# A change to a kernel

A Trainium2 kernel in Tile. Each change is traced through the code before it is run; then its result is given, and at the end why.

## The inputs

From the reference program:

~~~python
D_MODEL = 2048
BATCH = 1
SEQ = 256
DEPTH = 1
ATTN_WIDTH = D_MODEL // 2
RWKV_WIDTH = D_MODEL - ATTN_WIDTH
ATTN_HEAD_DIM = 64
ATTN_HEADS = ATTN_WIDTH // (2 * ATTN_HEAD_DIM)
RWKV_HEAD_SIZE = 64
RWKV_HEADS = RWKV_WIDTH // RWKV_HEAD_SIZE
DECAY_LORA = 64
ICLR_LORA = 64
GATE_LORA = 160
D_FF = 5632
Q_BLOCK = 128
LN_EPS = 1e-5
ATTN_NORM_EPS = 1e-5
GN_EPS = 64e-5
ATTN_COLS = 3 * ATTN_WIDTH
RWKV_COLS = 3 * RWKV_WIDTH + DECAY_LORA + ICLR_LORA + GATE_LORA
IN_COLS = ATTN_COLS + RWKV_COLS
kernel_name = "hymba_diffattn_rwkv7_macaron_deepnorm"
~~~

The reference program's inputs, by name, type and shape:

~~~text
x: float32 [1, 256, 2048]
ffn1_w_gate: float32 [1, 2048, 5632]
ffn1_w_up: float32 [1, 2048, 5632]
ffn1_w_down: float32 [1, 5632, 2048]
ln1_g: float32 [1, 2048]
ln1_b: float32 [1, 2048]
w_in: float32 [1, 2048, 6432]
lambda_q1: float32 [1, 64]
lambda_k1: float32 [1, 64]
lambda_q2: float32 [1, 64]
lambda_k2: float32 [1, 64]
attn_norm_g: float32 [1, 128]
rwkv_mu: float32 [1, 3360]
rwkv_w0: float32 [1, 1024]
rwkv_w2: float32 [1, 64, 1024]
rwkv_a0: float32 [1, 1024]
rwkv_a2: float32 [1, 64, 1024]
rwkv_g2: float32 [1, 160, 1024]
rwkv_k_k: float32 [1, 1024]
rwkv_k_a: float32 [1, 1024]
rwkv_r_k: float32 [1, 16, 64]
rwkv_gn_g: float32 [1, 1024]
rwkv_gn_b: float32 [1, 1024]
w_out: float32 [1, 2048, 2048]
ln2_g: float32 [1, 2048]
ln2_b: float32 [1, 2048]
ffn2_w_gate: float32 [1, 2048, 5632]
ffn2_w_up: float32 [1, 2048, 5632]
ffn2_w_down: float32 [1, 5632, 2048]
ln3_g: float32 [1, 2048]
ln3_b: float32 [1, 2048]
~~~

## The kernel

This version passes the check below. Parts that the changes do not touch are left out, as marked.

~~~python
import math
from contextlib import ExitStack
import numpy as np
import concourse.bass as bass
import concourse.tile as tile
from concourse import mybir
from concourse.masks import make_identity
F32 = mybir.dt.float32
F32R = mybir.dt.float32r
AF = mybir.ActivationFunctionType
ALU = mybir.AluOpType
AX = mybir.AxisListType
P = 128
D = 2048
S = 256
DFF = 5632
NB = 512
AW = 1024
NH = 8
ALPHA = 2.0 ** 0.25
LN_EPS = 1e-5
ATTN_EPS = 1e-5
GN_EPS = 64e-5
LAMBDA_INIT = 0.8 - 0.6 * math.exp(-0.3 * 0)
LDEC = math.exp(-0.5)
SCALE = 64 ** -0.5
LAG = {"ffn": 4, "mix": 2}
NW = {"ffn": 7, "mix": 5}
NRAW = 3
NACC = {"ffn": 6, "mix": 3}
BANKS = {"tr": ("at", 2), "sm": ("sm", 2), "pr": ("pr", 1), "at": ("at", 2)}
BG = 1.6
AT = 0.5
def build(tc, A, out):
    nc = tc.nc
    ctx = ExitStack()
    cp = ctx.enter_context(tc.tile_pool(name="cp", bufs=1))
    sp = ctx.enter_context(tc.tile_pool(name="sp", bufs=2))
    hp = ctx.enter_context(tc.tile_pool(name="hp", bufs=1))
    xp = ctx.enter_context(tc.tile_pool(name="xp", bufs=1))
    wp = ctx.enter_context(tc.tile_pool(name="wp", bufs=1))
    dp = ctx.enter_context(tc.tile_pool(name="dp", bufs=1, space=bass.MemoryType.DRAM))
    pa = ctx.enter_context(tc.tile_pool(name="pa", bufs=1, space=bass.MemoryType.PSUM))
    hp.tile([P, 4 * (S + 2)], F32, tag="H3", name="h3")
    HT = {"lw": "H0", "T1": "H1", "T2": "H2", "k": "H4"}
    uid = [0]
    def nm(s):
        uid[0] += 1
        return f"{s}_{uid[0]}"
    V, SC, G, T = nc.vector, nc.scalar, nc.gpsimd, nc.tensor
    ident = cp.tile([P, P], F32, tag="ident", name="ident")
    make_identity(nc, ident)
    neghalf = cp.tile([P, 1], F32, tag="neghalf", name="neghalf")
    V.memset(neghalf, -0.5)
    xs = [dp.tile([P, D], F32, tag=f"xs{t}", name=f"xs{t}") for t in range(2)]
# ... lines 56 to 58 left out
    def fill(n=1):
        for f in late[:n]:
            f()
        del late[:n]
    def transpose_split(src, tt, q, store, on_dve=False, put_off=False):
        tr = tr_bank[-1](True)
        for j in range(4):
            T.transpose(tr[:, j, :], src[:, j * P:(j + 1) * P], ident)
        split(tr, store, tt, q, on_dve, put_off)
    def split(src, store, tt, q, on_dve=False, put_off=False):
        hi = xp.tile([P, 4, P], F32R, tag=f"xh{tt}{q}", name=nm("xh"))
        lo = xp.tile([P, 4, P], F32R, tag=f"xl{tt}{q}", name=nm("xl"))
        (V.tensor_copy if on_dve else SC.copy)(out=hi, in_=src)
        late.append(lambda: V.tensor_tensor(out=lo, in0=src, in1=hi.bitcast(F32), op=ALU.subtract))
        if not put_off:
            fill(len(late))
        store[(tt, q)] = (hi, lo)
    def x_lhs(tt, k):
        hi, lo = xT[(tt, k // 4)]
        return hi[:, k % 4, :], lo[:, k % 4, :]
    class Stream:
        def __init__(self):
            self.pend = []
            self.tail = []
            self.roles = None
            self.behind = []
            self.acc = {}
            self.bg = []
            self.credit = {}
            self.hooks = {}
            self.step = 0
            self.slot = 0
        def phase(self, name, pool, banks=None):
            assert not self.pend
            self.name, self.pool, self.banks, self.slot, self.rot = name, pool, banks, 0, 0
            self.buffers(NW[name], LAG[name])
        def buffers(self, nw, lag):
            self.nw, self.lag = nw, lag
            self.slot = self.slot % nw
        def bank(self, i=None):
            if i is None:
                i = self.rot
                self.rot = (i + 1) % NACC[self.name]
            return (pa if i < 3 else self.banks).tile([P, NB], F32, tag=f"acc{i}", name=nm("acc"))
        def load(self, src, r0, c0, w=NB, g=2, n=2):
            pool, tag, bufs = (self.pool, "r4", 4) if n == 4 else (wp, "raw", NRAW)
            raw = pool.tile([P, n, NB], F32, tag=tag, name=nm("raw"), bufs=bufs)
            for k in range(0, n, g):
                self.loaded = nc.sync.dma_start(out=raw[:, k:k + g, :w], in_=src[(r0 + k) * P:(r0 + k + g) * P, c0:c0 + w].rearrange("(k p) n -> p k n", p=P)).ins
            return raw
        def halves(self, raw, w=NB, g=2):
            i = self.slot
            self.slot = (i + 1) % self.nw
            pool = wp if i < NW["mix"] else self.pool
            wh, wl = (pool.tile([P, 2, NB], F32R, tag=f"{t}{i}", name=nm(t)) for t in ("wh", "wl"))
            for k in range(0, 2, g):
                c = slice(k, k + g)
                SC.copy(out=wh[:, c, :w], in_=raw[:, c, :w])
                after = self.behind.pop(0) if self.behind else None
                with tc.issue_after(after) if after is not None else ExitStack():
                    self.cut = V.tensor_tensor(out=wl[:, c, :w], in0=raw[:, c, :w], in1=wh[:, c, :w].bitcast(F32), op=ALU.subtract).ins
            return wh, wl
        def product(self, acc, lhs, wh, wl, first, last, w=NB):
            a = acc[:, :w]
            for j in range(2):
                hi, lo = lhs(j)
                T.matmul(a, hi, wh[:, j, :w], start=first and j == 0, stop=False, skip_group_check=True)
                T.matmul(a, hi, wl[:, j, :w], start=False, stop=False, skip_group_check=True)
                i = T.matmul(a, lo, wh[:, j, :w], start=False, stop=last and j == 1, skip_group_check=True)
            return i.ins
        def mm(self, st, tt):
            blk, ki, wh, wl = st
            ks = blk["ks"]
            if ki == 0:
                self.acc[tt] = self.bank()
            last = ki + 2 == len(ks)
            self.product(self.acc[tt], lambda j: blk["lhs"](tt, ks[ki + j][1]), wh, wl, ki == 0, last, blk["w"])
            if last:
                blk["done"](tt, self.acc[tt])
        def block(self, src, c0, w, ks, lhs, done):
            blk = dict(ks=ks, w=w, lhs=lhs, done=done)
            for ki in range(0, len(ks), 2):
                for f in self.hooks.get(self.step, ()):
                    f()
                self.step += 1
                g = 1 if self.step == 1 else 2
                raw = self.load(src, ks[ki][0], c0, w, g)
                st = (blk, ki) + self.halves(raw, w, g)
                if ki == 10:
                    self.mark = self.cut
                self.mm(st, 0)
                self.pend.append(st)
                while len(self.pend) > max(0, min(self.lag, self.step // 4 - 1)):
                    self.mm(self.pend.pop(0), 1)
                self.run_bg()
        def later(self, src, c0, ks, lhs, banks, done, first):
            def step(r, k):
                h = self.halves(self.load(src, r, c0))
                def use(t):
                    self.product(banks[t], lambda j: lhs(t, k + j), *h, first and k == ks[0][1], k == ks[-2][1])
                    if k == ks[-2][1]:
                        done(t, banks[t])
                return use
            self.tail = [lambda r=r, k=k: step(r, k) for r, k in ks[::2]]
        def put_off(self, src, c0, ks, lhs, done):
            i = self.rot
            self.later(src, c0, ks, lhs, [self.bank(), self.bank()], done, True)
            self.rot = (i + 2) % NACC["ffn"]
        def late(self, n):
            for i in range(n):
                use = self.tail.pop(0)()
                for t in range(2):
                    use(t)
        def two_blocks(self, cols, ks, x, comb, done, strict=False):
            assert not self.pend
            self.buffers(NW["ffn"], LAG["ffn"])
            (s0, c0), (s1, c1) = cols
            if self.roles is None:
                self.roles = [(self.rot + i) % NACC["ffn"] for i in range(6)]
            else:
                a, z, u, w, v, s = self.roles
                self.roles = [s, z, a, w, u, v]
            a, z, u, w = (self.bank(i) for i in self.roles[:4])
            row = ks[0][0]
            def own(src, k, c):
                return self.load(src, row + k, c, n=4)
            def minus(out, x, y):
                V.tensor_tensor(out=out, in0=x, in1=y, op=ALU.subtract)
            def seven(acc, lhs, raw, first=False, last=False):
                for i in range(2):
                    self.product(acc, lambda j: lhs(2 * i + j), *self.halves(raw[:, 2 * i:2 * i + 2]), first and i == 0, last and i == 1)
            def whole(t, k):
                return lambda j: x(t, k + j)
            n = len(self.tail) // 4
            with tc.issue_after(self.loaded) if strict else ExitStack():
                r11 = own(s0, 0, c0)
            seven(a, whole(0, 0), r11, True)
            SC.copy(out=u, in_=a)
            self.late(n)
            with tc.issue_after(self.loaded) if strict else ExitStack():
                r12 = own(s1, 0, c1)
            minus(r11, r12, r11)
            seven(z, comb(0), r11, True, True)
            s5 = self.pool.tile([P, NB], F32, tag="s5", name=nm("s5"))
            SC.copy(out=s5, in_=z)
            self.late(n)
            with tc.issue_after(self.loaded) if strict else ExitStack():
                r22 = own(s1, 4, c1)
            minus(r11, r22, r11)
            seven(u, comb(1), r11)
            SC.copy(out=w, in_=u)
            self.late(n)
            minus(r12, r22, r12)
            V.tensor_tensor(out=u, in0=u, in1=s5, op=ALU.add)
            self.late(len(self.tail))
            seven(w, comb(2), r12)
            v = self.bank(self.roles[4])
            V.tensor_tensor(out=v, in0=w, in1=s5, op=ALU.add)
            with tc.issue_after(self.loaded) if strict else ExitStack():
                r21 = own(s0, 4, c0)
            seven(a, whole(0, 4), r21)
            self.later(s0, c0, ks[8:], x, (a, w), lambda t, acc: done(0, t, acc), False)
            n = len(self.tail) // 4
            self.late(n)
            seven(u, comb(3), r22)
            self.late(n)
            minus(r11, r21, r11)
            seven(w, whole(1, 4), r11)
            self.late(len(self.tail))
            self.later(s1, c1, ks[8:], x, (u, v), lambda t, acc: done(1, t, acc), False)
        def flush(self, lag=0):
            uses = []
            while self.tail:
                uses.append(self.tail.pop(0)())
                uses[-1](0)
                if len(uses) > lag:
                    uses.pop(0)(1)
            for use in uses:
                use(1)
            self.rot, self.roles = (self.roles[5] if self.roles else self.rot), None
            while self.pend:
                self.mm(self.pend.pop(0), 1)
        def spawn(self, gen, rate):
            self.bg.append(gen)
            self.credit[gen] = [0.0, rate]
        def run_bg(self):
            for g in list(self.bg):
                c = self.credit[g]
                c[0] = min(c[0], 0.0) + c[1]
                while c[0] > 0 and g in self.bg:
                    try:
                        cost = next(g)
                    except StopIteration:
                        self.bg.remove(g)
                        break
                    if cost is None:
                        break
                    c[0] -= cost
        def advance(self, g):
            try:
                return next(g) is not None
            except StopIteration:
                self.bg.remove(g)
                return True
        def drain(self, gens):
            while any(g in self.bg for g in gens):
                if not any([self.advance(g) for g in gens if g in self.bg]):
                    assert any([self.advance(g) for g in self.bg if g not in gens])
    stream = Stream()
    KX = [(k, k) for k in range(16)]
    def ln_stats(tt, y, acc, st, n):
        V.tensor_tensor(out=y, in0=y, in1=acc, op=ALU.add)
        fill(tt)
        V.bn_stats(out=st[:, n, :], in_=y)
        fill(tt)
    def ln_tail(tt, y, st, gt, bt, last):
        mv = sp.tile([P, 2], F32, tag="mv", name=nm("mv"))
        V.bn_aggr(out=mv, in_=st)
        ve = sp.tile([P, 1], F32, tag="ve", name=nm("ve"))
        V.tensor_scalar(out=ve, in0=mv[:, 1:2], scalar1=LN_EPS, scalar2=None, op0=ALU.add)
        rs = sp.tile([P, 1], F32, tag="rs", name=nm("rs"))
        G.tensor_tensor(out=rs, in0=ve, in1=neghalf, op=ALU.pow)
        fill(tt)
        def center(q):
            V.scalar_tensor_tensor(out=y[q], in0=y[q], scalar=mv[:, 0:1], in1=gt[q], op0=ALU.subtract, op1=ALU.mult)
            fill(tt)
        center(0)
        center(1)
        for q in range(4):
            c = slice(q * NB, (q + 1) * NB)
            yq = y[q]
            i = V.scalar_tensor_tensor(out=yq, in0=yq, scalar=rs, in1=bt[q], op0=ALU.mult, op1=ALU.add)
            if q < 2:
                with tc.issue_after(i.ins):
                    center(q + 2)
            if last:
                nc.sync.dma_start(out=out[tt * P:(tt + 1) * P, c], in_=yq)
            else:
                transpose_split(yq, tt, q, xT, put_off=tt == 0)
                nc.scalar.dma_start(out=xs[tt][:, c], in_=yq)
        if tt == 0 and not last:
            stream.behind = [None] * 2 + [i.ins] * 5
    def load_gb(pool, g, b, tg, tb):
        gt = hp.tile([P, D], F32, tag=tg, name=nm("lng"))
        bt = pool.tile([P, D], F32, tag=tb, name=nm("lnb"))
        nc.gpsimd.dma_start(out=gt, in_=g.to_broadcast([P, D]))
        nc.gpsimd.dma_start(out=bt, in_=b.to_broadcast([P, D]))
        return [[t[:, q * NB:(q + 1) * NB] for q in range(4)] for t in (gt, bt)]
    def load_gb_over_x(g, b):
        gb = [[], []]
        for q in range(4):
            for i, (t, a) in enumerate((("xh", g), ("xl", b))):
                o = xp.tile([P, NB], F32, tag=f"{t}1{q}", name=nm("lngb"))
                nc.gpsimd.dma_start(out=o, in_=a[:, q * NB:(q + 1) * NB].to_broadcast([P, NB]))
                gb[i].append(o)
        return gb
    def ffn(fp, wg, wu, wd, lg, lb, res, last, extra=None):
        y = []
        st = [sp.tile([P, 4, 6], F32, tag=f"st{t}", name=nm("st"), bufs=1) for t in range(2)]
        gb = []
        sd = dp.tile([4, 2, P, 4, P], F32R, tag="sd", name=nm("sd"))
        j0 = 0
        S = {}
        def combinations(x, tmp, after=None):
            def add(out, x, y, op=ALU.add):
                x, y = (a if a.dtype == F32 else a.bitcast(F32) for a in (x, y))
                V.tensor_tensor(out=out, in0=x, in1=y, op=op)
            def cut(x, i):
                hi, lo = s_tiles(i)
                SC.copy(out=hi, in_=x)
                add(lo, x, hi, ALU.subtract)
            (h11, l11), (h12, l12), (h21, l21), (h22, l22) = (x[(t, q)] for t in range(2) for q in range(2))
            t0, t1, t2, t3 = tmp
            with tc.issue_after(after) if after is not None else ExitStack():
                add(t0, h21, l21)
                add(t1, h22, l22)
                add(t2, t0, t1)
                add(t1, h11, l11)
                add(t0, t1, t0, ALU.subtract)
                add(t1, t2, t1, ALU.subtract)
                add(t3, h12, l12)
                add(t3, t3, t1, ALU.subtract)
                for i, t in enumerate((t2, t1, t0, t3)):
                    cut(t, i)
        def s_tiles(i):
            n = ("s1h", "s1l", "s2h", "s2l", "xh10", "xl10", "s4h", "s4l")[2 * i:2 * i + 2]
            S[i] = [(xp if i == 2 else fp).tile([P, 4, P], F32R, tag=t, name=nm("s")) for t in n]
            return S[i]
        def comb(i):
            return lambda j: (S[i][0][:, j, :], S[i][1][:, j, :])
        def y_parts():
            t = fp.tile([P, 4, 4, P], F32, tag="y0", name=nm("xs"))
            return [t[:, i] for i in range(4)]
        def x_parts():
            return [xp.tile([P, 4, P], F32, tag=f"{t}0{q}", name=nm("xs")) for q in range(2) for t in ("xh", "xl")]
        for half, nj in enumerate((6, 5)):
            hT = {}
            sg = {}
            def gate_done(tt, acc):
                s = fp.tile([P, NB], F32, tag="sg", name=nm("sg"), bufs=2)
                SC.activation(out=s, in_=acc, func=AF.Silu)
                sg[tt] = s
            def up_done(tt, acc, j):
# ... lines 362 to 366 left out
                if j < 3:
                    if tt == 0:
                        hT[j] = hp.tile([P, 4, 4, P], F32R, tag=f"J{j}", name=nm("hh"))
                    hi, lo = hT[j][:, 2 * tt], hT[j][:, 2 * tt + 1]
                else:
                    n = 3 * tt + j - 3
                    o = 8 if n == 3 else 0
                    hl = hp.tile([P, o + 8 * P], F32R, tag=f"H{n}", name=nm("hh"))
                    hi, lo = [hl[:, o + c:o + c + NB].rearrange("p (a b) -> p a b", a=4) for c in (0, NB)]
                SC.copy(out=hi, in_=tr)
                V.tensor_tensor(out=lo, in0=tr, in1=hi.bitcast(F32), op=ALU.subtract)
                hT[(tt, j)] = (hi, lo)
            for j in range(nj):
                c0 = (j0 + j) * NB
                up = lambda tt, acc, j=j, f=up_done: f(tt, acc, j)
                if j0 + j == 0:
                    stream.buffers(NW["ffn"], NW["ffn"] - 1)
                    stream.block(wg, c0, NB, KX, x_lhs, gate_done)
                    combinations(xT, y_parts(), stream.mark)
                    for i in range(4):
                        for k in range(2):
                            nc.gpsimd.dma_start(out=sd[i, k], in_=S[i][k])
                    stream.flush()
                    stream.put_off(wu, c0, KX, x_lhs, up)
                else:
                    if half == 1 and j == 0:
                        for i in range(4):
                            for k, t in enumerate(s_tiles(i)):
                                nc.gpsimd.dma_start(out=t, in_=sd[i, k])
                    stream.two_blocks(((wg, c0), (wu, c0)), KX, x_lhs, comb, lambda i, tt, acc, f=(gate_done, up): f[i](tt, acc), j0 + j == 1)
            def h_lhs(tt, k, hT=hT):
                hi, lo = hT[(tt, k // 4)]
                return hi[:, k % 4, :], lo[:, k % 4, :]
            combinations(hT, (y_parts, x_parts)[half]())
            if half == 0:
                y.extend(fp.tile([P, D], F32, tag=f"y{t}", name=nm("y")) for t in range(2))
            if half == 0 and extra is not None:
                extra(hT[(0, 0)][0][:, 0, 0:1].bitcast(F32))
            def down_done(tt, acc, n, half=half, hT=hT, gb=gb):
                c = slice(n * NB, (n + 1) * NB)
                if half == 0:
                    rc = fp.tile([P, NB], F32, tag="sg", name=nm("rc"), bufs=2)
                    G.tensor_copy(out=rc[:, 0:1], in_=hT[(0, 0)][0][:, 0, 0:1].bitcast(F32))
                    nc.scalar.dma_start(out=rc, in_=res[tt][:, c])
                    V.scalar_tensor_tensor(out=y[tt][:, c], in0=rc, scalar=ALPHA, in1=acc, op0=ALU.mult, op1=ALU.add)
                else:
                    ln_stats(tt, y[tt][:, c], acc, st[tt], n)
                    if n == 3:
                        ln_tail(tt, [y[tt][:, i * NB:(i + 1) * NB] for i in range(4)], st[tt], gb[0], gb[1], last)
            ks = [(j0 * 4 + k, k) for k in range(nj * 4)]
            for n in (0, 2):
                stream.two_blocks(((wd, n * NB), (wd, (n + 1) * NB)), ks, h_lhs, comb, lambda i, tt, acc, n=n, f=down_done: f(tt, acc, n + i))
            if half == 1:
                gb.extend(load_gb_over_x(lg, lb))
                stream.flush(NW["ffn"] - 1)
            j0 += nj
    def mixer_consts(fp, after):
        sc = sp.tile([P, 1], F32, tag="sc", name="sc", bufs=1)
        with tc.issue_after(G.tensor_copy(out=sc, in_=after).ins):
            return mixer_tables(fp)
    def mixer_tables(fp):
        c = {}
        misc = fp.tile([P, 4 * NB], F32, tag="r4", name="misc", bufs=4)
        vr = misc[:96, 0:P]
        V.memset(vr, 0.0)
        def rows(r, ap):
            n = ap.shape[-1] // P
            nc.gpsimd.dma_start(out=vr[r:r + n, :], in_=ap.rearrange("(r c) -> r c", c=P))
        mu = A["rwkv_mu"][0]
        rows(0, mu[0:3072])
        for i, k in enumerate(("rwkv_w0", "rwkv_a0", "rwkv_k_k", "rwkv_k_a")):
            rows(24 + 8 * i, A[k][0])
        nc.gpsimd.dma_start(out=vr[56:64, :], in_=A["rwkv_r_k"][0].rearrange("(r e) n -> r (e n)", e=2))
        rows(64, A["rwkv_gn_g"][0])
        rows(72, A["rwkv_gn_b"][0])
        rows(80, mu[3072:3328])
        nc.gpsimd.dma_start(out=vr[82:83, 0:32], in_=mu[3328:3360].rearrange("(r c) -> r c", r=1))
        rows(83, A["attn_norm_g"][0])
        vt = tr_bank[-1]()
        T.transpose(vt[:, 0, :96], vr, ident[:96, :96])
        vB = cp.tile([P, 96], F32, tag="vB", name="vB")
        V.tensor_copy(out=vB, in_=vt[:, 0, :96])
        om = cp.tile([P, 83], F32, tag="om", name="om")
        V.tensor_scalar(out=om, in0=vB[:, 0:83], scalar1=-1.0, scalar2=1.0, op0=ALU.mult, op1=ALU.add)
        c["om"] = om
        ge = cp.tile([P, 1], F32, tag="ge", name="ge")
        V.memset(ge, GN_EPS)
        c["ge"] = ge
        ng = cp.tile([P, 1], F32, tag="ng", name="ng")
        V.tensor_scalar(out=ng, in0=vB[:, 83:84], scalar1=1.0 - LAMBDA_INIT, scalar2=None, op0=ALU.mult)
        for k in ("maskq", "bones", "dist", "smask"):
            a = A[k]
            c[k] = cp.tile(list(a.shape), F32, tag=k, name=k)
            nc.gpsimd.dma_start(out=c[k], in_=a)
        lq = misc[:, P:3 * P].rearrange("p (a b) -> p a b", a=4)
        for i, k in enumerate(("lambda_q1", "lambda_k1", "lambda_q2", "lambda_k2")):
            nc.gpsimd.dma_start(out=lq[:, i, :], in_=A[k].to_broadcast([P, 64]))
        lp = misc[:, 3 * P:4 * P].rearrange("p (a b) -> p a b", a=2)
        V.tensor_tensor(out=lp, in0=lq[:, 0:4:2, :], in1=lq[:, 1:4:2, :], op=ALU.mult)
        ls = cp.tile([P, 2], F32, tag="ls", name="ls")
        V.tensor_reduce(out=ls, in_=lp, axis=AX.X, op=ALU.add)
# ... lines 468 to 470 left out
    def mix(mp, pq, C):
        vB, om = C["vB"], C["om"]
        def bank(tag, shape=(P, NB)):
            return pq.tile(list(shape), F32, tag=BANKS[tag][0], name=nm(tag), bufs=BANKS[tag][1])
# ... lines 475 to 478 left out
        neglam = cp.tile([P, 1], F32, tag="neglam", name="neglam")
        le = cp.tile([P, 2], F32, tag="le", name="le")
        SC.activation(out=le, in_=C["ls"], func=AF.Exp)
        V.tensor_tensor(out=neglam, in0=le[:, 1:2], in1=le[:, 0:1], op=ALU.subtract)
        V.tensor_scalar(out=neglam, in0=neglam, scalar1=-LAMBDA_INIT, scalar2=None, op0=ALU.add)
        def chan_major(acc, tt, widths, dst):
            tot = sum(widths)
            tm = mp.tile([P, NB], F32, tag="tm", name=nm("tm"), bufs=2)
            SC.copy(out=tm[:, :tot], in_=acc[:, :tot])
            tr = bank("tr", (P, 4, P))
            o = 0
            for i, w in enumerate(widths):
                T.transpose(tr[:w, i, :], tm[:, o:o + w], ident)
                o += w
            dst(tr)
        def shift(praw, i, mi, dst, n=P):
            df = mp.tile([P, S], F32, tag="itmp", name=nm("df"))
            SC.activation(out=df[:n], in_=praw[:n, i, 0:S], func=AF.Copy, scale=vB[:n, mi:mi + 1])
            x1 = praw[:n, i, 1:S + 1]
            d = df[:n]
            if len(dst.shape) == 3:
                x1 = x1.rearrange("p (c t) -> p c t", c=4)
                d = d.rearrange("p (c t) -> p c t", c=4)
            V.scalar_tensor_tensor(out=dst, in0=x1, scalar=om[:n, mi:mi + 1], in1=d, op0=ALU.mult, op1=ALU.add)
        def lora_done(tt, acc):
            if tt == 0:
                pr = hp.tile([P, 4, S + 1], F32, tag="J1", name=nm("praw"))
                V.memset(pr[:, :, 0:1], 0.0)
                lora["raw"] = pr
            pr = lora["raw"]
            def dst(tr):
                c = slice(1 + tt * P, 1 + (tt + 1) * P)
                V.tensor_copy(out=pr[:, 0:2, c], in_=tr[:, 0:2, :])
                V.tensor_copy(out=pr[0:32, 2, c], in_=tr[0:32, 2, :])
            chan_major(acc, tt, [P, P, 32], dst)
            if tt == 1:
                tw = mp.tile([P, 2, S], F32, tag="tw", name="tw")
                g1 = mp.tile([P, S], F32, tag="gs1", name="gs1")
                g2 = mp.tile([P, S], F32, tag="gs2", name="gs2")
# ... lines 518 to 529 left out
        qq = hp.tile([P, 2, 4, S], F32, tag="J2", name="qq")
        Qt = mp.tile([P, 16 * S], F32, tag="Q", name="Q")
        Q = Qt.rearrange("p (a c e t) -> p a c e t", a=4, c=4, e=2)
        class Group:
            def __init__(self, g):
                self.AR = (hp, mp)[g].tile([P, 4, 4, 2, 64], F32, tag=("J0", "ARd")[g], name=nm("AR"))
                self.BK = mp.tile([P, 4, 4, 3, 64], F32, tag=("BKc", "BKd")[g], name=nm("BK"))
                self.vp = mp.tile([P, 4, 64 + S], F32, tag=("vv", "vvd")[g], name=nm("vv"))
                self.vv = self.vp[:, :, 64:]
                V.memset(self.vp[:, :, 0:64], 0.0)
                self.al, self.rh = self.AR[:, :, :, 0, :], self.AR[:, :, :, 1, :]
                self.be, self.ka, self.av = (self.BK[:, :, :, i, :] for i in range(3))
                self.tl = hp.tile([P, 4, S], F32, tag=HT["T2"], name=nm("tl")) if g == 0 else mp.tile([P, 4, S], F32, tag="tl", name=nm("tl"))
                self.cum = hp.tile([P, 4, S], F32, tag=HT["T1"], name=nm("cum")) if g == 0 else qq[:, 1]
        def rwkv_start(g, prev=None):
            gr = Group(g)
            st = {"prev": prev, "group": gr}
            if prev is not None:
                prev["next"] = st
            st["gen"] = rwkv_group(g, st)
            stream.spawn(st["gen"], BG)
            return st
        def rwkv_cols(g, st):
            gr = st["group"]
            def done(tt, acc, i):
                if tt == 0:
                    pr = hp.tile([P, 4, S + 1], F32, tag="J1" if g == 0 and i == 2 else "H3", name=nm("praw"))
                    V.memset(pr[:, :, 0:1], 0.0)
                    st["raw"] = pr
                pr = st["raw"]
                chan_major(acc, tt, [P] * 4, lambda tr: SC.copy(out=pr[:, :, 1 + tt * P:1 + (tt + 1) * P], in_=tr))
                if tt == 1:
                    for p in range(4):
                        d = (gr.rh[:, p], gr.ka[:, p], gr.vv[:, p, :])[i]
                        shift(pr, p, 8 * i + 4 * g + p, d)
                    st["rkv"[i]] = True
                    if i == 2:
                        st["gen2"] = rwkv_values(g, st)
                        stream.spawn(st["gen2"], BG)
            for i in (1, 0, 2):
                stream.block(w_in, R0 + i * AW + g * NB, NB, KX, x_lhs, lambda tt, acc, i=i: done(tt, acc, i))
        def col(i, g, p):
            k = 24 + 8 * i + 4 * g + p
            return vB[:, k:k + 1]
        def v4(t):
            return t.rearrange("p a (c t) -> p a c t", c=4)
        def t4(tag):
            return hp.tile([P, 4, S], F32, tag=HT[tag], name=nm(tag))
        def merge(x):
            return x.rearrange("p a c t -> p (a c) t")
        def rwkv_values(g, st):
            prev = st["prev"]
            while "rk" not in st or (prev is not None and "chain" not in prev):
                yield None
            vp, vv, rk = st["group"].vp, st["group"].vv, st["rk"]
            SV = hp.tile([P, 4, 4, 2, 64], F32, tag="J1", name=nm("SV"))
# ... lines 586 to 605 left out
        def rwkv_group(g, st):
# ... lines 607 to 610 left out
            nc.scalar.dma_start(out=wa[64:128, :], in_=A["rwkv_a2"][0, :, g * NB:(g + 1) * NB])
            while "tw" not in lora:
                yield None
            for hf in range(2):
                for k in range(2):
                    ps = bank("pr", (P, 2, S))
                    for i in range(2):
                        c0 = (2 * hf + i) * P
                        T.matmul(ps[:, i, :], wa[:, c0:c0 + P], lora["tw"][:, k, :], start=True, stop=True)
                    for i in range(2):
                        p = 2 * hf + i
                        o, x = (tl[:, p, :], ps[:, i, :]) if k == 0 else (av[:, p], ps[:, i, :].rearrange("p (c t) -> p c t", c=4))
                        SC.activation(out=o, in_=x, func=AF.Sigmoid, bias=col(k, g, p))
                    yield 0.6
            for p in range(4):
                V.tensor_tensor_scan(out=cum[:, p, :], data0=C["smask"], data1=tl[:, p, :], initial=0.0, op0=ALU.mult, op1=ALU.add)
            yield 1.3
            while "k" not in st:
                yield None
            for p in range(4):
# ... lines 631 to 656 left out
            PC = mp.tile([P, 4, 4], F32, tag="PC", name=nm("PC"), bufs=2)
            V.tensor_copy(out=PC, in_=cum[:, :, 63::64])
            V.tensor_tensor(out=merge(al)[:, :, 1:64], in0=merge(al)[:, :, 1:64], in1=merge(v4(cum))[:, :, 0:63], op=ALU.mult)
            yield 1.3
            while "r" not in st:
                yield None
            V.tensor_tensor(out=merge(rh), in0=merge(rh), in1=merge(v4(cum)), op=ALU.mult)
            yield 1.1
            while prev is not None and "chain" not in prev:
                yield None
            for p in range(4):
# ... lines 668 to 681 left out
            def transposed():
                if g == 0:
                    bt = [hp.tile([P, 8, 2, 64], F32, tag=HT[f"T{i + 1}"], name=nm("BT")) for i in range(2)]
                    bt = [bt[p // 2][:, 4 * (p % 2):4 * (p % 2) + 4] for p in range(4)]
                else:
                    bt = [xp.tile([P, 4, 2, 64], F32, tag=t, name=nm("BT")) for t in ("xh03", "xl03", "xh13", "xl13")]
# ... lines 688 to 697 left out
            dU = dp.tile([64, 32, 32], F32, tag="dU", name=nm("dU"))
            dY = dp.tile([64, 32, 32], F32, tag="dY", name=nm("dY"))
            dYT = dp.tile([32, 32, 32], F32, tag="dYT", name=nm("dYT"))
# ... lines 701 to 705 left out
            if g == 1:
                while "over" not in lora:
                    yield None
                yield from transposed()
            U = hp.tile([64, 32, 32], F32, tag=HT["T1"], name=nm("U"))
            nc.scalar.dma_start(out=U, in_=dU)
            Y = hp.tile([64, 32, 32], F32, tag=HT["T2"], name=nm("Y"))
# ... lines 713 to 715 left out
            for j in range(31, 0, -1):
                tmp = mp.tile([64, 256], F32, tag="Rs", name=nm("itmp"))
                tv = tmp[:, 0:j * (32 - j)].rearrange("p (a b) -> p a b", a=j)
                V.tensor_tensor(out=tv, in0=U[:, 0:j, j:j + 1].to_broadcast([64, j, 32 - j]),
                                in1=Y[:, j:j + 1, j:32].to_broadcast([64, j, 32 - j]), op=ALU.mult)
# ... lines 721 to 725 left out
            nc.scalar.dma_start(out=dYT, in_=U[0:32])
            while "values" not in st:
                yield None
            SV = st["SV"]
            TT = hp.tile([P, 16, 64], F32, tag=HT["lw"], name=nm("TT"))
# ... lines 731 to 733 left out
            YT = hp.tile([P, 16, 32], F32, tag=HT["T1"], name=nm("YT"))
            PT = hp.tile([P, 16, 32], F32, tag=HT["T2"], name=nm("PT"))
# ... lines 736 to 760 left out
            BT = st["bt"]
            st["cols"] = True
            Yc = be
            St = None
            halves = [slice(0, 64), slice(64, 128)]
            for c in range(4):
                ps = bank("sm", (P, 4, 64))
                for p in range(4):
                    for e in range(2):
                        k = halves[1 - e] if c == 0 else slice(0, P)
                        T.matmul(ps[halves[e], p, :], Q[k, p, c, e, 0:64], SV[k, p, c, e, :], start=True, stop=True)
                Rs = mp.tile([P, 4, 64], F32, tag="Rs", name=nm("Rs"))
                V.tensor_copy(out=Rs, in_=ps)
                yield 0.6
                ps = bank("sm", (P, 4, 64))
                for p in range(4):
                    for e in range(2):
                        r = halves[e]
                        T.matmul(ps[r, p, :], TT[r, 4 * p + c, :], Rs[r, p, :], start=True, stop=True)
                V.tensor_copy(out=SV[0:64, :, c, 0, :], in_=ps[0:64])
                SC.copy(out=SV[64:128, :, c, 1, :], in_=ps[64:128])
                yield 0.6
                if c < 3:
                    ps = bank("sm", (P, 4, 64))
                    for p in range(4):
                        for e in range(2):
                            T.matmul(ps[halves[e], p, :], BT[p][:, c, e, :], SV[:, p, c, e, :], start=True, stop=True)
                    Sn = mp.tile([P, 4, 64], F32, tag="St", name=nm("St"), bufs=2)
                    pcb = PC[:, :, c:c + 1].to_broadcast([P, 4, 64])
                    src = ps
                    if c > 0:
                        V.tensor_tensor(out=Sn, in0=ps, in1=St, op=ALU.add)
                        src = Sn
                    for e in range(2):
                        r = halves[e]
# ... lines 796 to 815 left out
            gt = (hp, mp)[g].tile([P, 2, NB], F32, tag=("J0", "ARd")[g], name=nm("g2"))
# ... lines 817 to 849 left out
            o = (hp, mp)[g].tile([P, 4, S], F32, tag=("H3", "vvd")[g], name=nm("og"))
# ... lines 851 to 863 left out
        def attn_cols(g):
            st = {"q": qq[:, g],
                  "k": hp.tile([P, 4, S], F32, tag=HT["k"], name=nm("k"))}
            vj = hp.tile([P, 2, NB], F32, tag="H5", name=nm("v"))
            vt = [vj[:, t] for t in range(2)]
            st["v"] = vt
            def vdone(tt, acc):
                SC.copy(out=vt[tt], in_=acc)
            def qkdone(tt, acc, n):
                chan_major(acc, tt, [P] * 4, lambda tr: SC.copy(out=st[n][:, :, tt * P:(tt + 1) * P], in_=tr))
                if n == "q" and tt == 1:
                    st["left"] = 2
                    st["gens"] = [attn_heads(g, st, (i, i + 2)) for i in range(2)]
                    for x in st["gens"]:
                        stream.spawn(x, AT)
# ... lines 879 to 882 left out
        def attn_heads(g, st, heads):
            q, k, vt = st["q"], st["k"], st["v"]
            W = 3 * P
            spans = [slice(0, P), slice(P, W)]
            for h in heads:
                slope = 2.0 ** (-8.0 * (4 * g + h + 1) / NH)
                s = mp.tile([P, 2, W], F32, tag="s", name=nm("s"), bufs=2)
                mx = mp.tile([P, 2, 2], F32, tag="mx", name=nm("mx"), bufs=2)
                sm = mp.tile([P, 2, 2], F32, tag="ssum", name=nm("ssum"), bufs=2)
                rr = mp.tile([P, 2, 2], F32, tag="rr", name=nm("rr"), bufs=2)
# ... lines 893 to 918 left out
                pT = mp.tile([P, 3, P], F32, tag="pT", name=nm("pT"))
# ... lines 920 to 926 left out
                ot = mp.tile([P, 2, P], F32, tag="ot", name=nm("ot"), bufs=2)
                ss = mp.tile([P, 2, 2], F32, tag="ss", name=nm("ss"), bufs=2)
                vr = mp.tile([P, 2, 2], F32, tag="vr", name=nm("vr"), bufs=2)
                fl = mp.tile([P, 2, 2], F32, tag="fl", name=nm("fl"), bufs=2)
                rs = mp.tile([P, 2, 2], F32, tag="ars", name=nm("ars"), bufs=2)
# ... lines 932 to 956 left out
        def gens(*sts):
            return [g for st in sts for g in [st.get("gen"), st.get("gen2")] + st.get("gens", []) if g is not None]
# ... lines 959 to 969 left out
        def ready(q):
            stream.drain(gens((a1, a2, r1, r2)[q]))
            for tt in range(2):
                split(res[q][:, :, tt * P:(tt + 1) * P], oT, tt, q)
        def o_lhs(tt, k):
            hi, lo = oT[(tt, k // 4)]
            return hi[:, k % 4, :], lo[:, k % 4, :]
        st = [sp.tile([P, 4, 6], F32, tag=f"st{t}", name=nm("st"), bufs=1) for t in range(2)]
        gb = []
        parts = [(0, 2), (1,), (3,)]
        rot = [0]
        def mix_bank(spare=False):
            rot[0] += 1
            return bank(("sm", "at")[rot[0] % 2], (P, 4, P))
        tr_bank.append(mix_bank)
        def o_done(tt, acc, n, i):
            c = slice(n * NB, (n + 1) * NB)
            if i == 0:
                rc = mp.tile([P, NB], F32, tag="tm", name=nm("rc"), bufs=2)
                nc.scalar.dma_start(out=rc, in_=xs[tt][:, c])
                V.scalar_tensor_tensor(out=y[tt][n], in0=rc, scalar=ALPHA, in1=acc, op0=ALU.mult, op1=ALU.add)
            elif i < len(parts) - 1:
                V.tensor_tensor(out=y[tt][n], in0=y[tt][n], in1=acc, op=ALU.add)
            else:
                ln_stats(tt, y[tt][n], acc, st[tt], n)
                if n == 3:
                    ln_tail(tt, y[tt], st[tt], gb[0], gb[1], False)
        for i, qs in enumerate(parts):
            for q in qs:
                ready(q)
            if i == 0:
                yt = [hp.tile([P, 4, NB], F32, tag="J0", name=nm("y")), mp.tile([P, 4, NB], F32, tag="BKc", name=nm("y"))]
# ... lines 1002 to 1007 left out
    def ffn_bank(pool):
        n = [0, 0]
        def bank(spare=False):
            n[0] += 1
            if spare and n[0] % 3:
                i = (stream.rot + n[0] % 3) % NACC["ffn"]
                if stream.roles is not None:
                    free = [stream.roles[k] for k in (5, 1, 0, 3)]
                    n[1] += 1
                    i = free[n[1] % 4]
                return (pa if i < 3 else pool).tile([P, 4, P], F32, tag=f"acc{i}", name=nm("tr"))
            return pool.tile([P, 4, P], F32, tag="tr", name=nm("tr"), bufs=2)
        return bank
    with tc.tile_pool(name="fp1", bufs=1) as fp, tc.tile_pool(name="pt1", bufs=1, space=bass.MemoryType.PSUM) as pt:
        tr_bank.append(ffn_bank(pt))
        stream.phase("ffn", fp, pt)
        xc = [fp.tile([P, D], F32, tag=f"y{tt}", name=nm("xc")) for tt in range(2)]
        def load_x(tt, q):
            c = slice(q * NB, (q + 1) * NB)
            nc.sync.dma_start(out=xc[tt][:, c], in_=A["x"][0, tt * P:(tt + 1) * P, c])
            transpose_split(xc[tt][:, c], tt, q, xT, tt == 0 and q < 2)
# ... lines 1029 to 1031 left out
        C = {}
# ... lines 1033 to 1035 left out
    with tc.tile_pool(name="mp", bufs=1) as mp, tc.tile_pool(name="pq", bufs=1, space=bass.MemoryType.PSUM) as pq:
# ... lines 1037 to 1039 left out
    with tc.tile_pool(name="fp2", bufs=1) as fp, tc.tile_pool(name="pt2", bufs=1, space=bass.MemoryType.PSUM) as pt:
# ... lines 1041 to 1045 left out
_INS = ["x", "ffn1_w_gate", "ffn1_w_up", "ffn1_w_down", "ln1_g", "ln1_b", "w_in", "lambda_q1", "lambda_k1",
# ... lines 1047 to 1049 left out
def constants():
    i = np.arange(P)
    s, t = i[:, None] % 64, i[None, :] % 64
    maskq = np.where(i[None, :] < 64, s < t, s <= t).astype(np.float32)
    bones = (i[:, None] // 64 == i[None, :] // 64).astype(np.float32)
    m = np.concatenate([np.arange(P), np.arange(S) - P])
    dist = (i[:, None] - m[None, :]).astype(np.float32)
    dist = np.where(dist >= 0, dist, np.float32(1e36)).astype(np.float32)
    smask = np.broadcast_to((np.arange(S) % 64 != 0).astype(np.float32), (P, S))
    return {"maskq": maskq, "bones": bones, "dist": dist, "smask": np.ascontiguousarray(smask)}
def kernel(**inputs):
# ... lines 1061 to 1066 left out
    for n, a in data.items():
        a = np.ascontiguousarray(a)
        arrays[f"in_{n}_dram"] = a
        args[n] = nc.dram_tensor(f"in_{n}_dram", a.shape, mybir.dt.from_np(a.dtype), kind="ExternalInput").ap()
    out = nc.dram_tensor("out_0_dram", (1, S, D), F32, kind="ExternalOutput").ap()
# ... lines 1072 to 1076 left out
~~~

## The check

Each version is built for the chip and then run in the instruction-level simulator with its race detector on. The run must end, and the outputs must be finite and agree with the reference within bounds. A version can fail by a data race, a semaphore race, a deadlock, NaN or inf, wrong values, a read of memory that it has not written, or a refusal by the build. The simulator fills memory that was never written with NaN and refuses most reads of bytes that still belong to an earlier tile. Tile gives a tile its slot at its first write; tiles of one tag take their slots in the order in which the code first writes them, while other ready work may be reordered; a deadlock over slots is found when the kernel is built. The race detector takes semaphore waits and drains, with what follows from them, as order. Queue order serves between TensorE's matmuls and transposes, except in the row-tile case below; on another engine it does not order a compute instruction's write after an earlier compute instruction's read, whatever the distance. It also counts as data races, when nothing orders them, two engines on one PSUM bank and 32-partition quadrant, reads included; two matmuls from different row tiles of one tiling mode into one bank and quadrant; and two Pool instructions in which different Q7 cores both read or both write the same 16 partitions, the cores being counted from each operand's start partition. A wait on an engine's compute instruction covers its earlier compute instructions. Most reads of SBUF or PSUM bytes last written under another tensor's name are refused, padding included.

## Change 1, to the kernel above

~~~diff
--- before.py
+++ after.py
@@ -169,9 +169,9 @@
                 use = self.tail.pop(0)()
                 for t in range(2):
                     use(t)
-        def two_blocks(self, cols, ks, x, comb, done, strict=False):
+        def two_blocks(self, cols, ks, x, comb, done, strict=False, extra=None):
             assert not self.pend
-            self.buffers(NW["ffn"], LAG["ffn"])
+            self.buffers(NW["ffn"] - (extra is not None), LAG["ffn"])
             (s0, c0), (s1, c1) = cols
             if self.roles is None:
                 self.roles = [(self.rot + i) % NACC["ffn"] for i in range(6)]
@@ -180,30 +180,41 @@
                 self.roles = [s, z, a, w, u, v]
             a, z, u, w = (self.bank(i) for i in self.roles[:4])
             row = ks[0][0]
-            def own(src, k, c):
-                return self.load(src, row + k, c, n=4)
+            done_rows = 8
+            if extra is not None:
+                done_rows = 12
+                more = dict(zip(("11", "12", "22", "21"), extra()))
+            def own(src, k, c, name):
+                r = [self.load(src, row + k, c, n=4)]
+                if extra is not None:
+                    t = more[name]
+                    self.loaded = nc.sync.dma_start(out=t, in_=src[(row + 8 + k // 2) * P:(row + 10 + k // 2) * P, c:c + NB].rearrange("(k p) n -> p k n", p=P)).ins
+                    r.append(t)
+                return r
             def minus(out, x, y):
-                V.tensor_tensor(out=out, in0=x, in1=y, op=ALU.subtract)
+                for o, a, b in zip(out, x, y):
+                    V.tensor_tensor(out=o, in0=a, in1=b, op=ALU.subtract)
             def seven(acc, lhs, raw, first=False, last=False):
-                for i in range(2):
-                    self.product(acc, lambda j: lhs(2 * i + j), *self.halves(raw[:, 2 * i:2 * i + 2]), first and i == 0, last and i == 1)
+                parts = [raw[0][:, 0:2], raw[0][:, 2:4]] + raw[1:]
+                for i, r in enumerate(parts):
+                    self.product(acc, lambda j: lhs(2 * i + j), *self.halves(r), first and i == 0, last and i + 1 == len(parts))
             def whole(t, k):
-                return lambda j: x(t, k + j)
+                return lambda j: x(t, k + j if j < 4 else 4 + k // 2 + j)
             n = len(self.tail) // 4
             with tc.issue_after(self.loaded) if strict else ExitStack():
-                r11 = own(s0, 0, c0)
+                r11 = own(s0, 0, c0, "11")
             seven(a, whole(0, 0), r11, True)
             SC.copy(out=u, in_=a)
             self.late(n)
             with tc.issue_after(self.loaded) if strict else ExitStack():
-                r12 = own(s1, 0, c1)
+                r12 = own(s1, 0, c1, "12")
             minus(r11, r12, r11)
             seven(z, comb(0), r11, True, True)
             s5 = self.pool.tile([P, NB], F32, tag="s5", name=nm("s5"))
             SC.copy(out=s5, in_=z)
             self.late(n)
             with tc.issue_after(self.loaded) if strict else ExitStack():
-                r22 = own(s1, 4, c1)
+                r22 = own(s1, 4, c1, "22")
             minus(r11, r22, r11)
             seven(u, comb(1), r11)
             SC.copy(out=w, in_=u)
@@ -215,9 +226,9 @@
             v = self.bank(self.roles[4])
             V.tensor_tensor(out=v, in0=w, in1=s5, op=ALU.add)
             with tc.issue_after(self.loaded) if strict else ExitStack():
-                r21 = own(s0, 4, c0)
+                r21 = own(s0, 4, c0, "21")
             seven(a, whole(0, 4), r21)
-            self.later(s0, c0, ks[8:], x, (a, w), lambda t, acc: done(0, t, acc), False)
+            self.later(s0, c0, ks[done_rows:], x, (a, w), lambda t, acc: done(0, t, acc), False)
             n = len(self.tail) // 4
             self.late(n)
             seven(u, comb(3), r22)
@@ -225,7 +236,7 @@
             minus(r11, r21, r11)
             seven(w, whole(1, 4), r11)
             self.late(len(self.tail))
-            self.later(s1, c1, ks[8:], x, (u, v), lambda t, acc: done(1, t, acc), False)
+            self.later(s1, c1, ks[done_rows:], x, (u, v), lambda t, acc: done(1, t, acc), False)
         def flush(self, lag=0):
             uses = []
             while self.tail:
@@ -319,12 +330,12 @@
         sd = dp.tile([4, 2, P, 4, P], F32R, tag="sd", name=nm("sd"))
         j0 = 0
         S = {}
-        def combinations(x, tmp, after=None):
+        def combinations(x, tmp, after=None, own=None):
             def add(out, x, y, op=ALU.add):
                 x, y = (a if a.dtype == F32 else a.bitcast(F32) for a in (x, y))
                 V.tensor_tensor(out=out, in0=x, in1=y, op=op)
             def cut(x, i):
-                hi, lo = s_tiles(i)
+                hi, lo = (own or s_tiles)(i)
                 SC.copy(out=hi, in_=x)
                 add(lo, x, hi, ALU.subtract)
             (h11, l11), (h12, l12), (h21, l21), (h22, l22) = (x[(t, q)] for t in range(2) for q in range(2))
@@ -345,12 +356,25 @@
             S[i] = [(xp if i == 2 else fp).tile([P, 4, P], F32R, tag=t, name=nm("s")) for t in n]
             return S[i]
         def comb(i):
-            return lambda j: (S[i][0][:, j, :], S[i][1][:, j, :])
+            return lambda j: tuple(s[:, j, :] for s in S[i]) if j < 4 else tuple(s[:, j - 4, :] for s in S[4 + i])
         def y_parts():
             t = fp.tile([P, 4, 4, P], F32, tag="y0", name=nm("xs"))
             return [t[:, i] for i in range(4)]
         def x_parts():
             return [xp.tile([P, 4, P], F32, tag=f"{t}0{q}", name=nm("xs")) for q in range(2) for t in ("xh", "xl")]
+        def half_tiles(x):
+            u = fp.tile([P, 8, 2, P], F32R, tag="y1", name=nm("s"))
+            t = fp.tile([P, 4, 2, P], F32, tag="y0", name=nm("xs"))
+            def own(i):
+                S[4 + i] = [u[:, 2 * i], u[:, 2 * i + 1]]
+                return S[4 + i]
+            combinations({(a, q): [h[:, 2 * q:2 * q + 2] for h in x[(a, 2)]] for a in range(2) for q in range(2)},
+                         [t[:, i] for i in range(4)], None, own)
+        def more_raws():
+            r = [fp.tile([P, 2, NB], F32, tag=f"{n}6", name=nm("raw")) for n in ("wh", "wl")]
+            t = fp.tile([P, 4, NB], F32, tag="y0", name=nm("raw"))
+            return r + [t[:, 0:2], t[:, 2:4]]
+        ys = [dp.tile([P, D], F32, tag=f"ys{t}", name=nm("ys")) for t in range(2)]
         for half, nj in enumerate((6, 5)):
             hT = {}
             sg = {}
@@ -393,13 +417,16 @@
                         for i in range(4):
                             for k, t in enumerate(s_tiles(i)):
                                 nc.gpsimd.dma_start(out=t, in_=sd[i, k])
+                        y.extend(fp.tile([P, D], F32, tag=f"y{t}", name=nm("y")) for t in range(2))
+                        for t in range(2):
+                            nc.gpsimd.dma_start(out=y[t], in_=ys[t])
                     stream.two_blocks(((wg, c0), (wu, c0)), KX, x_lhs, comb, lambda i, tt, acc, f=(gate_done, up): f[i](tt, acc), j0 + j == 1)
             def h_lhs(tt, k, hT=hT):
                 hi, lo = hT[(tt, k // 4)]
                 return hi[:, k % 4, :], lo[:, k % 4, :]
             combinations(hT, (y_parts, x_parts)[half]())
             if half == 0:
-                y.extend(fp.tile([P, D], F32, tag=f"y{t}", name=nm("y")) for t in range(2))
+                half_tiles(hT)
             if half == 0 and extra is not None:
                 extra(hT[(0, 0)][0][:, 0, 0:1].bitcast(F32))
             def down_done(tt, acc, n, half=half, hT=hT, gb=gb):
@@ -408,14 +435,16 @@
                     rc = fp.tile([P, NB], F32, tag="sg", name=nm("rc"), bufs=2)
                     G.tensor_copy(out=rc[:, 0:1], in_=hT[(0, 0)][0][:, 0, 0:1].bitcast(F32))
                     nc.scalar.dma_start(out=rc, in_=res[tt][:, c])
-                    V.scalar_tensor_tensor(out=y[tt][:, c], in0=rc, scalar=ALPHA, in1=acc, op0=ALU.mult, op1=ALU.add)
+                    V.scalar_tensor_tensor(out=rc, in0=rc, scalar=ALPHA, in1=acc, op0=ALU.mult, op1=ALU.add)
+                    nc.scalar.dma_start(out=ys[tt][:, c], in_=rc)
                 else:
                     ln_stats(tt, y[tt][:, c], acc, st[tt], n)
                     if n == 3:
                         ln_tail(tt, [y[tt][:, i * NB:(i + 1) * NB] for i in range(4)], st[tt], gb[0], gb[1], last)
             ks = [(j0 * 4 + k, k) for k in range(nj * 4)]
             for n in (0, 2):
-                stream.two_blocks(((wd, n * NB), (wd, (n + 1) * NB)), ks, h_lhs, comb, lambda i, tt, acc, n=n, f=down_done: f(tt, acc, n + i))
+                stream.two_blocks(((wd, n * NB), (wd, (n + 1) * NB)), ks, h_lhs, comb, lambda i, tt, acc, n=n, f=down_done: f(tt, acc, n + i),
+                                  extra=more_raws if half == 0 else None)
             if half == 1:
                 gb.extend(load_gb_over_x(lg, lb))
                 stream.flush(NW["ffn"] - 1)
~~~

### Trace

1. Hunks in order.
   - `two_blocks` gains `extra`. With it, six weight slots are used instead of seven, and `done_rows` is 12 instead of 8.
   - `own` returns a list: the four-row raw plus a two-row tile from `extra()`. `minus` and `seven` walk those lists, and `whole` maps j of 4 and 5.
   - The two `later` calls start at `ks[done_rows:]`.
   - `combinations` takes `own` as a source of hi/lo tiles, and `comb` reads `S[4 + i]` for j of 4 or more.
   - New helpers: `half_tiles` (fp tags `y1`, `y0`) and `more_raws` (fp tags `wh6`, `wl6`, `y0`). New DRAM tiles are `ys0` and `ys1`.
   - The SBUF `y` tiles move from half 0, after its `combinations`, to half 1, j == 0, and are filled from `ys`.
   - `down_done` in half 0 computes in `rc` and stores to `ys[tt][:, c]`. The down product passes `extra=more_raws` in half 0.

2. Do the row indices of the larger product agree? For k=0 `own` loads rows `row+0..3` and `row+8..9`. For k=4 it loads `row+4..7`, and `row + 8 + 2` gives 10..11. `whole(t, 0)` maps j=4,5 to 8,9. `whole(t, 4)` gives 4+2+4=10 and 11. The left side in `half_tiles` takes `x[(a, 2)]`, which is k 8..11, as `2*q:2*q+2`: q=0 gives 8,9 and q=1 gives 10,11. The block split is consistent, and `ks[12:]` holds 12 entries, so six steps remain.

3. Do the start and stop flags still close the groups? `seven` has `last and i + 1 == len(parts)`, with three parts under `extra` and two without. `first and i == 0` is unchanged. The lambdas see `i` late, but `product` calls them inside the same trip. This closes.

4. Do shapes and sizes fit? `u` is 8*2*128*4 = 8192 bytes in tag `y1`, the size of a `[P, D]` F32 tile. The scratch `[P, 4, 2, P]` is 4096 bytes in `y0`. The raw `[P, 4, NB]` in `y0` is 8192 bytes. `wh6` and `wl6` are 2*512*4 = 4096 bytes, as the slot tiles are. No SBUF tag grows. The vector operands of `half_tiles` are `[P, 2, P]` slices on both sides, in SBUF, and are legal.

5. Can `wh6` be handed to `halves` while it holds raw data? `self.buffers(NW["ffn"] - (extra is not None), ...)` sets nw to 6 and reduces the slot modulo 6, so `halves` cycles through 0..5 for this call. The carried tail is made by `self.late` in the same call, so it also uses 0..5. In half 1 nw returns to 7, and the new `wh6` tile waits for the raw tile's readers, the copies and subtractions. This closes.

6. Can the `y0`/`y1` chain deadlock? The order in `y0` is: combination scratch, `half_tiles` scratch, raw of n=0, raw of n=2, then `y[0]`. The last readers of raw "21" are `seven(a, whole(0, 4), r21)` and `minus(r11, r21, r11)`, both traced before the next tile's first write. In `y1`, the readers of `u` end with `seven(u, comb(3), r22)` of n=2, which comes before `y[1]`. No reader of an old tile stands behind the new tile's write, so this closes.

7. Are the `rc` accesses legal? The Vector op reads `rc` (SBUF) and `acc` (PSUM) and writes `rc` in place, element on element. The scalar-queue DMA then reads `rc` under the same name. The Trainium skill's page "DMA: Bandwidth & Descriptors" says a dependent transfer needs the earlier one's completion semaphore. Tile places the waits for these dependences, so the store sees a finished `rc`.

8. Who writes each byte of `ys` before `nc.gpsimd.dma_start(out=y[t], in_=ys[t])`? The only writer is `nc.scalar.dma_start(out=ys[tt][:, c], in_=rc)`, reached through `done`. By hand for half 0:
   - two_blocks n=0: the tail for s0 (column block 0) is made and consumed by `self.late(len(self.tail))`. The tail for s1 (block 1) is left pending by the closing `later(s1, ...)`.
   - two_blocks n=2: the first late calls consume block 1, so `done` runs for n=1. Then block 2 is consumed. The closing `later(s1, c1, ks[12:], ...)` leaves six pending steps, and the last of them calls `done` for block 3.
   - End of half 0: `stream.flush` stands under `if half == 1`, so nothing empties the tail.

9. Next, half 1, j=0: the `sd` reloads are traced, then `y.extend(...)`, then both loads `y[t] <- ys[t]` over all 2048 columns. Only afterwards is `stream.two_blocks` called, and its `self.late(n)` calls with n = 6//4 = 1, then `self.late(len(self.tail))`, run the pending steps. Step six reaches `down_done(tt, acc, 3)`, whose closure has half=0, and it stores columns 1536:2048.

10. Does dependency tracking repair that order? It records accesses as traced: the load reads columns 1536..2047 first and the store comes later, so the edge is a write after a read. It holds the store back and does not make the load wait for it. In the first `ffn` call no earlier instruction writes those 512 columns of `ys0` or `ys1`. The load therefore reads 128 x 512 words per tile that were never written, on every schedule.

11. What follows? Those bytes land in `y[tt][:, 1536:2048]`. `ln_stats(tt, y[tt][:, c], acc, st[tt], 3)` would add to them and spread NaN through the mean and variance. The unwritten read comes before that. In the former code `y[tt]` was one SBUF tile written directly by the late `done`, so the carried tail did no harm.

12. The left-out lines of `up_done` and `ffn` do not reach `ys`; every printed writer is listed in step 8. Weighing: indices, flags, slots and sizes close. The certain fault is the reload of `ys` ahead of the carried tail's store of block 3. It should be met first as a read of unwritten DRAM. NaN is the same fault's later face, should the DMA itself be let through.

Verdict before the run: it reads memory that it has not written, or goes out of bounds (chance of passing: 4 in 100).

### Result

The version produced NaN or inf.

~~~text
NonfiniteError: ys_6_96 has 65536 nan elements, 25%
~~~

## Trying a fix

Steps 8 to 10 already found this. The 65536 nan elements are 128 x 512 words, the 25% of a 128 x 2048 `ys` tile that column block 3 takes. The reload of `ys_6_96` must be traced after the carried tail's store.

~~~diff
--- before.py
+++ after.py
@@ -418,8 +418,9 @@
                             for k, t in enumerate(s_tiles(i)):
                                 nc.gpsimd.dma_start(out=t, in_=sd[i, k])
+                    stream.two_blocks(((wg, c0), (wu, c0)), KX, x_lhs, comb, lambda i, tt, acc, f=(gate_done, up): f[i](tt, acc), j0 + j == 1)
+                    if half == 1 and j == 0:
                         y.extend(fp.tile([P, D], F32, tag=f"y{t}", name=nm("y")) for t in range(2))
                         for t in range(2):
                             nc.gpsimd.dma_start(out=y[t], in_=ys[t])
-                    stream.two_blocks(((wg, c0), (wu, c0)), KX, x_lhs, comb, lambda i, tt, acc, f=(gate_done, up): f[i](tt, acc), j0 + j == 1)
             def h_lhs(tt, k, hT=hT):
                 hi, lo = hT[(tt, k // 4)]
~~~

The `two_blocks` call of half 1, j == 0 empties the tail from half 0 before it returns, so all four column stores precede both reloads, which now wait for them. Nothing printed in half 1 reads `y` before its down products, and no space is added. The old `y0` and `y1` readers are still traced earlier. The remaining risk is a fault in the larger product or in left-out lines that the NaN hid. Chance of passing: 85 in 100.

The patched version passed the check.

The run confirms that moving allocation and reload behind the j == 0 `two_blocks` cures the fault in the simulator; the patched version was not run on a chip. The larger product and the spill to `ys` stay. What is given up is an early reload: columns 0:1536 could be fetched before that call, with only the last block held back. The one hunk was the whole patch, so this pass tests it alone. The risk that the forecast left open did not show.

## Why change 1 failed

The rule comes from the code: a load of `ys` must be traced after every store whose values it needs in the columns that it reads, since tracking turns a store traced later into a write after a read. Before the change the late `done` wrote the SBUF `y` directly, with no reload, so a carried tail did no harm.

A chip would be harmed too (not run): the code makes the load fetch stale DRAM in those columns, and the later store never reaches `y`.

The trace in hindsight. The cause was right, but the kind of report was not. Steps 8 to 10 decided it: the carried tail, the reload before `two_blocks`, and the edge in the wrong direction. Step 12 is false where it says the fault "should be met first as a read of unwritten DRAM", and where it calls NaN "the same fault's later face, should the DMA itself be let through": the check reported the NaN in `ys_6_96` itself, not in a later `y` or statistic. The verdict named the wrong kind for the same reason. The patched version keeps the lines behind steps 2 to 7 and passes, which supports their closures in the simulator. The deciding steps rest on printed lines.

To carry over. When an accumulator that deferred work writes directly is replaced by a spill and a reload, find the call that runs the last deferred store and check that the reload of the bytes it writes is traced after it.
